# A change to a kernel

A Trainium2 kernel in Tile. Each change is traced through the code before it is run; then its result is given, and at the end why.

## The inputs

From the reference program:

~~~python
D_MODEL = 1024
BATCH = 1
SEQ = 2048
DEPTH = 1
N_MIXERS = 3
N_RWKV = (DEPTH + 2) // N_MIXERS
N_RET = (DEPTH + 1) // N_MIXERS
N_MOBA = DEPTH // N_MIXERS
RWKV_HEAD = 64
RWKV_HEADS = D_MODEL // RWKV_HEAD
RWKV_DECAY_LORA = 64
RWKV_AAA_LORA = 64
RWKV_GATE_LORA = 160
RWKV_GN_EPS = 64e-5
RET_HEADS = 4
RET_QK_DIM = D_MODEL // RET_HEADS
RET_V_DIM = 2 * D_MODEL // RET_HEADS
RET_CHUNK = 128
RET_ROPE_BASE = 10000.0
RET_GN_EPS = 1e-5
MOBA_HEADS = 16
MOBA_HEAD_DIM = D_MODEL // MOBA_HEADS
MOBA_BLOCK = 256
MOBA_TOPK = 3
MOBA_Q_CHUNK = 16
FFN_DIM = 2816
CONV_WIDTH = 3
LN_EPS = 1e-5
DEEPNORM_ALPHA = (2 * DEPTH) ** 0.25
DEEPNORM_BETA = (8 * DEPTH) ** -0.25
kernel_name = 'hybrid_rwkv7_retnet_moba_convffn'
~~~

The reference program's inputs, by name, type and shape:

~~~text
x: float32 [1, 2048, 1024]
rwkv_mix: float32 [1, 6, 1024]
rwkv_w_rkv: float32 [1, 3, 1024, 1024]
rwkv_w0: float32 [1, 1024]
rwkv_w1: float32 [1, 1024, 64]
rwkv_w2: float32 [1, 64, 1024]
rwkv_a0: float32 [1, 1024]
rwkv_a1: float32 [1, 1024, 64]
rwkv_a2: float32 [1, 64, 1024]
rwkv_g1: float32 [1, 1024, 160]
rwkv_g2: float32 [1, 160, 1024]
rwkv_k_k: float32 [1, 1024]
rwkv_k_a: float32 [1, 1024]
rwkv_r_k: float32 [1, 16, 64]
rwkv_gn_g: float32 [1, 1024]
rwkv_gn_b: float32 [1, 1024]
rwkv_w_o: float32 [1, 1024, 1024]
ret_w_in: float32 [0, 1024, 6144]
ret_gn_g: float32 [0, 2048]
ret_gn_b: float32 [0, 2048]
ret_w_o: float32 [0, 2048, 1024]
moba_w_qkv: float32 [0, 1024, 3072]
moba_w_o: float32 [0, 1024, 1024]
ffn_w_in: float32 [1, 1024, 5632]
ffn_conv_w: float32 [1, 3, 5632]
ffn_conv_b: float32 [1, 5632]
ffn_w_out: float32 [1, 2816, 1024]
ln1_g: float32 [1, 1024]
ln1_b: float32 [1, 1024]
ln2_g: float32 [1, 1024]
ln2_b: float32 [1, 1024]
~~~

## The kernel

This version passes the check below. Parts that the changes do not touch are left out, as marked.

~~~python
# ... lines 1 to 3 stand in the diff
import concourse.bass as bass
import concourse.tile as tile
from concourse import mybir
F32 = mybir.dt.float32
F32R = mybir.dt.float32r
I32 = mybir.dt.int32
AF = mybir.ActivationFunctionType
OP = mybir.AluOpType
PSUM = bass.MemoryType.PSUM
DRAM = bass.MemoryType.DRAM
T, D, FF = 2048, 1024, 2816
NT = T // 128
KD = D // 128
NF = FF // 128
ALPHA = 2.0 ** 0.25
CDEC = math.exp(-0.5) / 2.0
LN_EPS = 1e-5
# ... lines 21 to 26 stand in the diff
        self.ndma = 0
    def ld(self, out, in_):
        return self.nc.sync.dma_start(out, in_)
    st = ld
    def mv(self, out, in_):
        return self.nc.gpsimd.dma_start(out, in_)
    def split(self, H, L, x):
        self.nc.scalar.activation(H, x, AF.Copy)
        self.nc.vector.tensor_tensor(L, x, H, op=OP.subtract)
    def mm3(self, ps, lH, lL, rH, rL, start, stop):
        nc = self.nc
        nc.tensor.matmul(ps, lH, rH, start=start, stop=False)
        nc.tensor.matmul(ps, lH, rL, start=False, stop=False)
        nc.tensor.matmul(ps, lL, rH, start=False, stop=stop)
    def rsqrt(self, pool, out, x, n):
        nc = self.nc
        t = pool.tile([128, n], I32, name=f"rsi{n}")
        nc.vector.tensor_scalar(t, x.bitcast(I32), 1, None, op0=OP.arith_shift_right)
        y = pool.tile([128, n], F32, name=f"rsy{n}")
        nc.vector.tensor_scalar(y.bitcast(I32), t, -1.0, float(0x5F3759DF), op0=OP.mult, op1=OP.add)
        w = pool.tile([128, n], F32, name=f"rsw{n}")
        for i in range(3):
# ... lines 49 to 70 stand in the diff
            self.x1T = [dram.tile([128, KD, 512], F32, name=f"x1T_{b}") for b in range(T // 512)]
            self.ax1 = [dram.tile([128, D], F32, name=f"ax1_{t}") for t in range(NT)]
            self.NU = [dram.tile([64, 1024], F32, name=f"NU_{t}") for t in range(NT)]
            self.XD = [dram.tile([64, 1024], F32, name=f"XD_{t}") for t in range(NT)]
            top = ctx.enter_context(tc.tile_pool(name="top", bufs=1))
            self.ident = top.tile([128, 128], F32, name="ident")
            self.ld(self.ident, a["c_ident"])
            if "A" in phases:
                self.phase_a()
            if "S" in phases:
                self.phase_s()
            if "W" in phases:
                self.phase_w()
            if "F" in phases:
                self.phase_f()
    def phase_a(self):
        tc, nc, a = self.tc, self.nc, self.a
        with ExitStack() as ctx:
            E = lambda **kw: ctx.enter_context(tc.tile_pool(**kw))
            cst = E(name="a_cst", bufs=1)
            wp = E(name="a_w", bufs=1)
            xp = E(name="a_x", bufs=2)
            xh = E(name="a_xh", bufs=9)
            wk = E(name="a_wk", bufs=2)
            sm = E(name="a_sm", bufs=2)
            pg = E(name="a_pg", bufs=4, space=PSUM)
            ph = E(name="a_ph", bufs=1, space=PSUM)
            pl = E(name="a_pl", bufs=2, space=PSUM)
# ... lines 99 to 130 left out
            def prep(xx, xT, mi):
                us = []
                for u in range(4):
                    xi = xp.tile([128, 2, 256], F32, name="xi", bufs=3)
                    for j in range(2):
                        k = u * 2 + j
                        nc.vector.scalar_tensor_tensor(xi[:, j], xx[:, k], mix[:, mi, k:k + 1], xT[:, k, 1:257],
                                                       op0=OP.mult, op1=OP.add)
                    H = xh.tile([128, 2, 256], F32R, name="xiH")
                    L = xh.tile([128, 2, 256], F32R, name="xiL")
                    self.split(H, L, xi)
                    us.append((H, L))
                return us
            for sw, (q, wi, mm, ml) in enumerate((("k", 1, 2, 4), ("v", 2, 3, 5), ("r", 0, 0, 1))):
# ... lines 145 to 173 left out
                for g in range(T // 256):
# ... lines 175 to 206 left out
                            hs = sm.tile([128, 256], F32, name="hs", tag="sg")
# ... lines 208 to 216 left out
                    for h in range(2):
                        c = slice(h * 512, h * 512 + 512)
                        for tl in range(2):
                            t = g * 2 + tl
                            ts = slice(tl * 128, tl * 128 + 128)
                            ps = pg.tile([128, 512], F32, name="ps")
# ... lines 223 to 234 left out
                            W = lambda nm: wk.tile([128, 512], F32, name=nm, bufs=1 if nm == "e6" else None)
                            v8 = lambda ap: ap.rearrange("p (h i) -> p h i", i=64)
                            bc8 = lambda ap: ap.unsqueeze(2).to_broadcast([128, 8, 64])
                            TT = nc.vector.tensor_tensor
                            if q == "k":
# ... lines 240 to 243 left out
                                kp = W("e3")
# ... lines 245 to 248 left out
                                sq = W("e2")
                                nc.scalar.activation(sq, kr, AF.Square)
                                ss = sm.tile([128, 8], F32, name="ss")
                                nc.vector.tensor_reduce(ss, v8(sq), mybir.AxisListType.X, OP.add)
                                nc.vector.tensor_scalar(ss, ss, 1e-24, None, op0=OP.max)
                                rn = sm.tile([128, 8], F32, name="rn")
# ... lines 255 to 261 left out
                            elif q == "v":
                                mu = sm.tile([128, 8], F32, name="ss")
                                nc.vector.tensor_reduce(mu, v8(ps), mybir.AxisListType.X, OP.add)
                                nc.vector.tensor_scalar(mu, mu, 1.0 / 64, None, op0=OP.mult)
                                vc = W("e1")
                                TT(v8(vc), v8(ps), bc8(mu), op=OP.subtract)
                                self.st(self.S["vc", t, h], vc)
                                v = W("e2")
                                nc.scalar.activation(v, ps, AF.Copy)
                                self.st(self.S["v", t, h], v)
                                gt = W("e3")
                                nc.scalar.activation(gt, p2, AF.Copy)
                                self.st(self.S["gate", t, h], gt)
                                gg = W("e4")
                                TT(gg, p2, rows["gn_g"][:, c], op=OP.mult)
                                self.st(self.S["gateg", t, h], gg)
                            else:
                                th = W("e1")
                                nc.scalar.activation(th, p2, AF.Tanh, scale=0.5)
                                self.st(self.S["th", t, h], th)
                                r = W("e2")
                                nc.scalar.activation(r, ps, AF.Copy)
                                self.st(self.S["r", t, h], r)
                                kp, v, gt = W("e3"), W("e4"), W("e6")
                                self.ld(kp, self.S["kp", t, h])
                                self.ld(v, self.S["v", t, h])
                                self.ld(gt, self.S["gate", t, h])
                                w = W("e5")
                                TT(w, ps, rows["r_k"][:, c], op=OP.mult)
                                TT(w, w, kp, op=OP.mult)
                                sb = sbon[:, t, h * 8:h * 8 + 8]
                                nc.vector.tensor_reduce(sb, v8(w), mybir.AxisListType.X, OP.add)
                                TT(v8(w), v8(v), bc8(sb), op=OP.mult)
# ... lines 295 to 300 stand in the diff
            E = lambda **kw: ctx.enter_context(tc.tile_pool(**kw))
# ... lines 302 to 313 stand in the diff
                return t
            triI = const("c_triI", [128, 128])
            triE = const("c_triE", [128, 128])
            gmask = const("c_gmask", [128, 128])
            cols = const("c_cols", [128, 8])
            xui = const("c_xui", [128, 512])
            nbI, nbIn, nbE, sel = cols[:, 0:1], cols[:, 1:2], cols[:, 2:3], cols[:, 3:5]
            XTs = []
            for i in range(2):
                x = cst.tile([128, 2, 8, 64], F32, name=f"XT{i}")
                nc.vector.memset(x, 0.0)
                XTs.append(x)
            es = lambda e: slice(64 * e, 64 * e + 64)
            eo = lambda tl: tl.rearrange("q (p e) i -> q p e i", e=2)
# ... lines 328 to 521 stand in the diff
        for h in range(2):
            nc.vector.bn_stats(st[:, h], x[:, h * 512:(h + 1) * 512])
        mv = sm.tile([128, 2], F32, name="bmv")
        nc.vector.bn_aggr(mv, st)
        ve = sm.tile([128, 1], F32, name="bve")
        nc.vector.tensor_scalar(ve, mv[:, 1:2], LN_EPS, None, op0=OP.add)
        rs = sm.tile([128, 1], F32, name="brs")
        self.rsqrt(sm, rs, ve, 1)
        nc.vector.tensor_scalar(out, x, mv[:, 0:1], rs, op0=OP.subtract, op1=OP.mult)
    def phase_w(self):
        tc, nc, a = self.tc, self.nc, self.a
        with ExitStack() as ctx:
            E = lambda **kw: ctx.enter_context(tc.tile_pool(**kw))
            cst = E(name="w_cst", bufs=1)
            wk = E(name="w_wk", bufs=2)
            sm = E(name="w_sm", bufs=2)
            pw = E(name="w_pw", bufs=4, space=PSUM)
            pz = E(name="w_pz", bufs=4, space=PSUM)
            TT = nc.vector.tensor_tensor
            gb = cst.tile([128, 2, KD], F32, name="ln1gb")
            self.ld(gb, a["ln1c"])
            ag, ab = cst.tile([128, D], F32, name="ag"), cst.tile([128, D], F32, name="ab")
            for dst, nm in ((ag, "ln1_g"), (ab, "ln1_b")):
                s = wk.tile([128, D], F32, name="wst")
                self.ld(s, bc_rows(a[nm]))
                nc.scalar.activation(dst, s, AF.Copy, scale=ALPHA)
            WH, WL = cst.tile([128, KD, D], F32R, name="woH"), cst.tile([128, KD, D], F32R, name="woL")
            for k in range(KD):
                s = wk.tile([128, D], F32, name="wst")
                self.ld(s, a["w_o"][k * 128:(k + 1) * 128])
# ... lines 552 to 559 stand in the diff
                for u in range(2):
                    ps = pw.tile([128, 4, 128], F32, name="tr")
                    for j in range(4):
                        k = u * 4 + j
                        nc.tensor.transpose(ps[:, j], yg[:, k * 128:(k + 1) * 128], self.ident)
                    self.split(yH[:, u * 4:u * 4 + 4], yL[:, u * 4:u * 4 + 4], ps)
                xr = wk.tile([128, D], F32, name="xr")
                for h in range(2):
                    c = slice(h * 512, h * 512 + 512)
                    z = pz.tile([128, 512], F32, name="z")
                    for k in range(KD):
                        self.mm3(z, yH[:, k], yL[:, k], WH[:, k, c], WL[:, k, c], k == 0, k == KD - 1)
                    nc.vector.scalar_tensor_tensor(xr[:, c], xt[:, c], ALPHA, z, op0=OP.mult, op1=OP.add)
                xn = wk.tile([128, D], F32, name="xn")
                self.ln(sm, xn, xr)
                xT = wk.tile([128, KD, 128], F32, name="x1Ts")
                for u in range(2):
                    ps = pw.tile([128, 4, 128], F32, name="tr")
                    for j in range(4):
                        k = u * 4 + j
                        nc.tensor.transpose(ps[:, j], xn[:, k * 128:(k + 1) * 128], self.ident)
                    for j in range(4):
                        k = u * 4 + j
                        nc.scalar.activation(xT[:, k], ps[:, j], AF.Identity, bias=gb[:, 1, k:k + 1],
                                             scale=gb[:, 0, k:k + 1])
                self.st(self.x1T[t // 4][:, :, (t % 4) * 128:(t % 4) * 128 + 128], xT)
                ax = wk.tile([128, D], F32, name="ax")
                TT(ax, xn, ag, op=OP.mult)
                TT(ax, ax, ab, op=OP.add)
                self.st(self.ax1[t], ax)
    def phase_f(self):
        tc, nc, a = self.tc, self.nc, self.a
        with ExitStack() as ctx:
            E = lambda **kw: ctx.enter_context(tc.tile_pool(**kw))
# ... lines 594 to 598 left out
            wk = E(name="f_wk", bufs=2)
            sm = E(name="f_sm", bufs=2)
            pu = E(name="f_pu", bufs=4, space=PSUM)
            po = E(name="f_po", bufs=4, space=PSUM)
            TT = nc.vector.tensor_tensor
# ... lines 604 to 611 left out
            for B in range(T // 512):
# ... lines 613 to 629 left out
                for f in range(NF):
                    cv = []
                    for j, fc in enumerate((f, NF + f)):
# ... lines 633 to 636 left out
                        ps = pu.tile([128, 512], F32, name="ps")
                        for k in range(KD):
                            self.mm3(ps, H[:, k], L[:, k], xs[k][0], xs[k][1], k == 0, k == KD - 1)
                        hb = wk.tile([128, 514], F32, name="hb")
# ... lines 641 to 681 left out
    kp = lambda w: w.reshape(KD, 128, -1).transpose(1, 0, 2)
# ... lines 683 to 736 left out
~~~

## The check

Each version is built for the chip and then run in the instruction-level simulator with its race detector on. The run must end, and the outputs must be finite and agree with the reference within bounds. A version can fail by a data race, a semaphore race, a deadlock, NaN or inf, wrong values, a read of memory that it has not written, or a refusal by the build. The simulator fills memory that was never written with NaN and refuses most reads of bytes that still belong to an earlier tile. Tile gives a tile its slot at its first write; tiles of one tag take their slots in the order in which the code first writes them, while other ready work may be reordered; a deadlock over slots is found when the kernel is built. The race detector takes semaphore waits and drains, with what follows from them, as order. Queue order serves between TensorE's matmuls and transposes, except in the row-tile case below; on another engine it does not order a compute instruction's write after an earlier compute instruction's read, whatever the distance. It also counts as data races, when nothing orders them, two engines on one PSUM bank and 32-partition quadrant, reads included; two matmuls from different row tiles of one tiling mode into one bank and quadrant; and two Pool instructions in which different Q7 cores both read or both write the same 16 partitions, the cores being counted from each operand's start partition. A wait on an engine's compute instruction covers its earlier compute instructions. Most reads of SBUF or PSUM bytes last written under another tensor's name are refused, padding included.

## Change 1, to the kernel above

~~~diff
--- before.py
+++ after.py
@@ -1,3 +1,4 @@
+import heapq
 import math
 from contextlib import ExitStack
 import numpy as np
@@ -21,6 +22,69 @@
 GN_EPS = 64e-5
 def bc_rows(ap, n=128):
     return bass.AP(tensor=ap.tensor, offset=ap.offset, ap=[[0, n], [1, ap.shape[-1]]])
+class Node:
+    __slots__ = ("eng", "dur", "lat", "prio", "fn", "deps", "take", "give", "left", "outs", "start")
+class Plan:
+    def __init__(self, slots):
+        self.free = dict(slots)
+        self.nodes = []
+    def add(self, eng, dur, prio, fn, deps=(), take=(), give=(), lat=None):
+        n = Node()
+        n.eng, n.dur, n.prio, n.fn = eng, dur, prio, fn
+        n.lat = {"PE": 0.2, "ACT": 0.25, "DVE": 0.13, "SP": 2.3}[eng] if lat is None else lat
+        n.take, n.give = take, give
+        n.deps = [d for d in deps if d is not None]
+        n.outs, n.left, n.start = [], len(n.deps), None
+        for d in n.deps:
+            d.outs.append(n)
+        self.nodes.append(n)
+        return n
+    def order(self):
+        ready = {}
+        for i, n in enumerate(self.nodes):
+            if not n.left:
+                heapq.heappush(ready.setdefault(n.eng, []), (n.prio, i, n))
+        idx = {id(n): i for i, n in enumerate(self.nodes)}
+        ev, now, busy, out, cnt = [], 0.0, {}, [], 0
+        while len(out) < len(self.nodes):
+            for eng, q in ready.items():
+                if busy.get(eng, 0.0) > now + 1e-9:
+                    continue
+                skipped = []
+                while q:
+                    x = heapq.heappop(q)
+                    n = x[2]
+                    need = {}
+                    for s in n.take:
+                        need[s] = need.get(s, 0) + 1
+                    if all(self.free[s] >= c for s, c in need.items()):
+                        for s in n.take:
+                            self.free[s] -= 1
+                        n.start = now
+                        busy[eng] = now + n.dur
+                        out.append(n)
+                        cnt += 1
+                        heapq.heappush(ev, (now + n.dur, cnt, "e", n))
+                        cnt += 1
+                        heapq.heappush(ev, (now + n.dur + n.lat, cnt, "d", n))
+                        break
+                    skipped.append(x)
+                for x in skipped:
+                    heapq.heappush(q, x)
+            if not ev:
+                raise RuntimeError(f"no group can start: {self.free}")
+            now = ev[0][0]
+            while ev and ev[0][0] <= now + 1e-9:
+                _, _, kind, n = heapq.heappop(ev)
+                if kind == "d":
+                    for s in n.give:
+                        self.free[s] += 1
+                    for m in n.outs:
+                        m.left -= 1
+                        if not m.left:
+                            heapq.heappush(ready.setdefault(m.eng, []), (m.prio, idx[id(m)], m))
+        self.span = now
+        return out
 class K:
     def __init__(self, tc, a, dbg=None):
         self.tc, self.nc, self.a, self.dbg = tc, tc.nc, a, dbg
@@ -49,22 +113,22 @@
             nc.vector.tensor_tensor(w, y, y, op=OP.mult)
             nc.vector.scalar_tensor_tensor(w, w, -0.5, x, op0=OP.mult, op1=OP.mult)
             nc.vector.scalar_tensor_tensor(out if i == 2 else y, w, 1.5, y, op0=OP.add, op1=OP.mult)
-    def run(self, phases="ASWF"):
+    def run(self, phases="ASWF", scratch=None):
         tc, nc, a = self.tc, self.nc, self.a
         with ExitStack() as ctx:
             dram = ctx.enter_context(tc.tile_pool(name="dram", bufs=1, space=DRAM))
-            self.dram = dram
             self.S = {}
+            mk = scratch or (lambda shape, name: dram.tile(shape, F32, name=name))
             for t in range(NT):
-                for q in ("vc", "v", "gate", "yg"):
-                    self.S[q, t] = dram.tile([128, D], F32, name=f"{q}_{t}")
-                self.S["gs", t] = dram.tile([128, 2, D], F32, name=f"gs_{t}")
+                for q in ("vc", "v", "gate", "Y"):
+                    self.S[q, t] = mk([128, D], f"{q}_{t}")
+                self.S["gs", t] = mk([128, 2, D], f"gs_{t}")
                 for h in range(2):
-                    self.S["in", t, h] = dram.tile([128, 5, 512], F32, name=f"in_{t}_{h}")
+                    self.S["in", t, h] = mk([128, 5, 512], f"in_{t}_{h}")
                     for i, q in enumerate(("r", "kp", "kkn", "b", "th")):
                         self.S[q, t, h] = self.S["in", t, h][:, i]
                     c = slice(h * 512, h * 512 + 512)
-                    for q in ("vc", "v", "gate", "yg"):
+                    for q in ("vc", "v", "gate", "Y"):
                         self.S[q, t, h] = self.S[q, t][:, c]
                     self.S["gateg", t, h] = self.S["gs", t][:, 0, c]
                     self.S["svbg", t, h] = self.S["gs", t][:, 1, c]
@@ -295,6 +359,9 @@
                                 TT(w, w, rows["gn_b"][:, c], op=OP.add)
                                 TT(w, w, gt, op=OP.mult)
                                 self.st(self.S["svbg", t, h], w)
+    TS = dict(T=31.0, lds=-14.0, hs=8.0, inv=17.0, mrg=45.0, uv=30.0, st=50.0, cs=9.0,
+              slots=dict(lds=2, pw=4, P=2, Pi=2, Pe=2, AR=3, BKn=3, Gm=3, PC=3, BKT=2, NUs=2, XU=2, XT=2, X11=1, mp=1,
+                         FT=1, UV=2, pc=3, Yt=2))
     def phase_s(self):
         tc, nc, a = self.tc, self.nc, self.a
         with ExitStack() as ctx:
@@ -302,12 +369,17 @@
             cst = E(name="s_cst", bufs=1)
             ldp = E(name="s_ld", bufs=2)
             wk = E(name="s_wk", bufs=2)
+            ch3 = E(name="s_ch3", bufs=3)
             ch2 = E(name="s_ch2", bufs=2)
             sm = E(name="s_sm", bufs=2)
             pw = E(name="s_pw", bufs=4, space=PSUM)
-            pc = E(name="s_pc", bufs=4, space=PSUM)
+            pm = E(name="s_pm", bufs=1, space=PSUM)
+            pc = E(name="s_pc", bufs=3, space=PSUM)
             TT = nc.vector.tensor_tensor
             CP = lambda out, in_, **kw: nc.scalar.activation(out, in_, AF.Copy, **kw)
+            MM = lambda out, l, r, **kw: nc.tensor.matmul(out, l, r, **{**dict(start=True, stop=True), **kw},
+                                                          skip_group_check=True)
+            ctx.enter_context(tc.manual_schedule())
             def const(nm, shape):
                 t = cst.tile(shape, F32, name=nm)
                 self.ld(t, a[nm])
@@ -328,194 +400,275 @@
             gm4 = gmask.unsqueeze(1).to_broadcast([128, 4, 128])
             st = {"S0": sm.tile([128, 8, 64], F32, name="state")}
             nc.vector.memset(st["S0"], 0.0)
-            LQ = ("r", "kp", "kkn", "b", "th")
             V = {}
-            def prep(t):
+            o = self.TS
+            pl = self.plan = Plan(o["slots"])
+            def tile_of(t, name, pool, shape, **kw):
+                V[t][name] = pool.tile(shape, F32, name=name, **kw)
+                return V[t][name]
+            prevS = None
+            for t in range(NT):
                 v = V[t] = {}
-                AR = v["AR"] = ch2.tile([128, 2, 8, 2, 64], F32, name="AR")
-                BKn = v["BKn"] = ch2.tile([128, 2, 16, 64], F32, name="BKn")
-                Gm = v["Gm"] = ch2.tile([128, 2, 2, 8, 128], F32, name="Gm")
-                UV = v["UV"] = ch2.tile([128, 2, 16, 64], F32, name="UV")
-                PC = v["PC"] = sm.tile([128, 8, 2], F32, name="PC")
-                pcp = pw.tile([128, 8, 2], F32, name="pcp", tag="pw")
-                lds = []
+                b = t * o["T"]
+                P = lambda off, b=b: b + off
+                grams, pcs, ars = [], [], {}
                 for h in range(2):
-                    l = ldp.tile([128, 5, 512], F32, name="lds")
-                    self.ld(l, self.S["in", t, h])
-                    lds.append({q: l[:, i] for i, q in enumerate(LQ)})
-                for c in range(2):
-                    src = self.S["vc", t][64 * c:64 * c + 64].rearrange("t (p e i) -> t p e i", e=2, i=64)
+                    hb = b + h * o["hs"]
+                    first = ("AR", "BKn", "Gm", "PC") if h == 0 else ()
+                    def f_load(t=t, h=h):
+                        l = tile_of(t, f"l{h}", ldp, [128, 5, 512], tag="lds")
+                        self.ld(l, self.S["in", t, h])
+                    n_l = pl.add("SP", 0.5, hb + o["lds"], f_load, take=("lds",), lat=5.2)
+                    def f_cs(t=t, h=h, tri=None, nm=None):
+                        ps = tile_of(t, nm, pw, [128, 512], tag="pw")
+                        MM(ps, tri, V[t][f"l{h}"][:, 4])
+                    n_ci = pl.add("PE", 0.86, hb, lambda f=f_cs: f(tri=triI, nm="csI"), [n_l], take=("pw",))
+                    n_ce = pl.add("PE", 0.86, hb + 0.1, lambda f=f_cs: f(tri=triE, nm="csE"), [n_l], take=("pw",))
+                    def f_exp(t=t, nm=None, src=None, bias=None, sc=None):
+                        x = tile_of(t, nm, wk, [128, 512])
+                        nc.scalar.activation(x, V[t][src], AF.Exp, bias=bias, scale=sc)
+                    n_P = pl.add("ACT", 0.57, hb + 0.2, lambda f=f_exp: f(nm="P", src="csI", bias=nbI, sc=-CDEC),
+                                 [n_ci], take=("P",))
+                    n_Pe = pl.add("ACT", 0.57, hb + 0.3, lambda f=f_exp: f(nm="Pe", src="csE", bias=nbE, sc=-CDEC),
+                                  [n_ce], take=("Pe",), give=("pw",))
+                    n_Pi = pl.add("ACT", 0.57, hb + 0.4, lambda f=f_exp: f(nm="Pi", src="csI", bias=nbIn, sc=CDEC),
+                                  [n_ci, n_P], take=("Pi",), give=("pw",))
+                    def f_alloc(t=t):
+                        tile_of(t, "AR", ch3, [128, 2, 8, 2, 64])
+                        tile_of(t, "BKn", ch3, [128, 2, 16, 64])
+                        tile_of(t, "Gm", ch3, [128, 2, 2, 8, 128])
+                        tile_of(t, "PC", sm, [128, 8, 2], bufs=3)
+                    def f_M(t=t, h=h, first=h == 0, f_alloc=f_alloc):
+                        l = V[t][f"l{h}"]
+                        if first:
+                            f_alloc()
+                        TT(l[:, 2], l[:, 2], V[t]["Pe"], op=OP.mult)
+                    def f_R(t=t, h=h):
+                        l = V[t][f"l{h}"]
+                        TT(l[:, 0], l[:, 0], V[t]["P"], op=OP.mult)
+                    n_M = pl.add("DVE", 0.6, hb + 0.5, f_M, [n_Pe], take=first, give=("Pe",))
+                    if h == 0:
+                        n_alloc = n_M
+                    n_R = pl.add("DVE", 0.6, hb + 0.6, f_R, [n_P])
+                    def f_pcp(t=t, h=h):
+                        pcp = tile_of(t, "pcp", pw, [128, 4, 2], tag="pw")
+                        for p in range(4):
+                            MM(pcp[:, p, :], V[t]["P"][:, p * 128:(p + 1) * 128], sel)
+                    n_pp = pl.add("PE", 0.4, hb + 0.7, f_pcp, [n_P, n_R], take=("pw",), give=("P",))
+                    def f_pc(t=t, h=h):
+                        CP(V[t]["PC"][:, 4 * h:4 * h + 4], V[t]["pcp"])
+                    pcs.append(pl.add("ACT", 0.1, hb + 0.8, f_pc, [n_pp, n_alloc], give=("pw",)))
+                    evs = []
+                    trs = []
+                    for i, n_x in ((0, n_M), (1, n_R)):
+                        def f_tr(t=t, h=h, i=i):
+                            l = V[t][f"l{h}"]
+                            ps = tile_of(t, f"tr{i}", pw, [128, 4, 2, 64], tag="pw")
+                            for p in range(4):
+                                nc.tensor.transpose(ps[:, p].rearrange("q c t -> q (c t)"),
+                                                    l[:, 2 - 2 * i, p * 128:(p + 1) * 128], self.ident)
+                        def f_ar(t=t, h=h, i=i):
+                            CP(V[t]["AR"][:, :, 4 * h:4 * h + 4, i].rearrange("q c p t -> q p c t"), V[t][f"tr{i}"],
+                               scale=1.0 if i else -1.0)
+                        n_t = pl.add("PE", 0.44, hb + 0.9 + 0.3 * i, f_tr, [n_x], take=("pw",))
+                        trs.append(n_t)
+                        evs.append(pl.add("ACT", 0.48, hb + 1.0 + 0.3 * i, f_ar, [n_t, n_alloc], give=("pw",)))
+                    ars[h] = evs
+                    n_bks = []
+                    for c in range(2):
+                        for part in range(2):
+                            def f_bk(t=t, h=h, c=c, part=part):
+                                l = V[t][f"l{h}"]
+                                pe8 = lambda ap, e: ap[es(c)].rearrange("t (p e i) -> t p e i", e=2, i=64)[:, :, e]
+                                dst = eo(V[t]["BKn"][:, c, 8 * h:8 * h + 8])
+                                for e in range(2):
+                                    rows = es(1 - e) if part else es(e)
+                                    TT(dst[rows, :, e], pe8(l[:, 1 if part else 3], e), pe8(V[t]["Pi"], e), op=OP.mult)
+                            last = c == 1 and part == 1
+                            n_bks.append(pl.add("DVE", 0.67, hb + 1.1 + c, f_bk, [n_Pi, n_alloc, n_R, n_M] +
+                                                (n_bks + trs if last else []), give=("Pi", "lds") if last else ()))
+                        def f_tb(t=t, h=h, c=c):
+                            ps = tile_of(t, f"tb{c}", pw, [128, 4, 128], tag="pw")
+                            for p in range(4):
+                                hd = 8 * h + 2 * p
+                                nc.tensor.transpose(ps[:, p], V[t]["BKn"][:, c, hd:hd + 2].rearrange("q e i -> q (e i)"),
+                                                    self.ident)
+                        def f_bt(t=t, h=h, c=c):
+                            x = tile_of(t, f"BKT{c}", wk, [128, 4, 128], tag="BKT")
+                            CP(x, V[t][f"tb{c}"])
+                        n_tb = pl.add("PE", 0.44, hb + 2.0 + c, f_tb, n_bks[2 * c:2 * c + 2], take=("pw",))
+                        n_bt = pl.add("ACT", 0.48, hb + 2.1 + c, f_bt, [n_tb], take=("BKT",), give=("pw",))
+                        gs = []
+                        for e in range(2):
+                            def f_g(t=t, h=h, c=c, e=e):
+                                G = tile_of(t, f"G{c}{e}", pw, [128, 4, 128], tag="pw")
+                                for p in range(4):
+                                    MM(G[:, p], V[t][f"BKT{c}"][es(e), p],
+                                       V[t]["AR"][es(e), c, 4 * h + p].rearrange("q a t -> q (a t)"))
+                            def f_gm(t=t, h=h, c=c, e=e):
+                                TT(V[t]["Gm"][:, e, c, 4 * h:4 * h + 4], V[t][f"G{c}{e}"], gm4, op=OP.mult)
+                            n_g = pl.add("PE", 0.87, hb + 2.2 + c + 0.1 * e, f_g, [n_bt] + evs + gs, take=("pw",),
+                                         give=("BKT",) if e else ())
+                            gs.append(n_g)
+                            grams.append(pl.add("DVE", 0.74, hb + 2.3 + c + 0.1 * e, f_gm, [n_g], give=("pw",)))
+                ib = b + o["inv"]
+                def f_nu(t=t):
                     for e in range(2):
-                        self.ld(eo(UV[:, c])[es(1 - e), :, e], src[:, :, e])
-                for h in range(2):
-                    l = lds[h]
-                    csI = pw.tile([128, 512], F32, name="csI", tag="pw")
-                    nc.tensor.matmul(csI, triI, l["th"], start=True, stop=True)
-                    csE = pw.tile([128, 512], F32, name="csE", tag="pw")
-                    nc.tensor.matmul(csE, triE, l["th"], start=True, stop=True)
-                    P = wk.tile([128, 512], F32, name="P")
-                    nc.scalar.activation(P, csI, AF.Exp, bias=nbI, scale=-CDEC)
-                    Pi = wk.tile([128, 512], F32, name="Pi")
-                    nc.scalar.activation(Pi, csI, AF.Exp, bias=nbIn, scale=CDEC)
-                    Pe = wk.tile([128, 512], F32, name="Pe")
-                    nc.scalar.activation(Pe, csE, AF.Exp, bias=nbE, scale=-CDEC)
-                    for p in range(4):
-                        nc.tensor.matmul(pcp[:, 4 * h + p, :], P[:, p * 128:(p + 1) * 128], sel, start=True, stop=True,
-                                         skip_group_check=True)
-                    M = wk.tile([128, 512], F32, name="M")
-                    TT(M, l["kkn"], Pe, op=OP.mult)
-                    R = wk.tile([128, 512], F32, name="R")
-                    TT(R, l["r"], P, op=OP.mult)
-                    pe8 = lambda ap, e: ap.rearrange("t (p e i) -> t p e i", e=2, i=64)[:, :, e]
-                    for c in range(2):
-                        rows = slice(64 * c, 64 * c + 64)
-                        dst = eo(BKn[:, c, 8 * h:8 * h + 8])
-                        for e in range(2):
-                            TT(dst[es(e), :, e], pe8(l["b"][rows], e), pe8(Pi[rows], e), op=OP.mult)
-                            TT(dst[es(1 - e), :, e], pe8(l["kp"][rows], e), pe8(Pi[rows], e), op=OP.mult)
-                    for i, (src, sc) in enumerate(((M, -1.0), (R, 1.0))):
-                        ps = pw.tile([128, 4, 128], F32, name="tr", tag="pw")
-                        for p in range(4):
-                            nc.tensor.transpose(ps[:, p], src[:, p * 128:(p + 1) * 128], self.ident)
-                        for c in range(2):
-                            CP(AR[:, c, 4 * h:4 * h + 4, i], ps[:, :, 64 * c:64 * c + 64], scale=sc)
-                    for c in range(2):
-                        ps = pw.tile([128, 4, 128], F32, name="tr", tag="pw")
-                        for p in range(4):
-                            hd = 8 * h + 2 * p
-                            nc.tensor.transpose(ps[:, p], BKn[:, c, hd:hd + 2].rearrange("q e i -> q (e i)"), self.ident)
-                        BKT = wk.tile([128, 4, 128], F32, name="BKT")
-                        CP(BKT, ps)
-                        for e in range(2):
-                            G = pw.tile([128, 4, 128], F32, name="G", tag="pw")
-                            for p in range(4):
-                                nc.tensor.matmul(G[:, p], BKT[es(e), p],
-                                                 AR[es(e), c, 4 * h + p].rearrange("q a t -> q (a t)"),
-                                                 start=True, stop=True, skip_group_check=True)
-                            TT(Gm[:, c, e, 4 * h:4 * h + 4], G, gm4, op=OP.mult)
-                CP(PC, pcp)
-            def inv(t):
-                v = V[t]
-                Gm, XT = v["Gm"], XTs[t % 2]
-                v["XT"] = XT
-                for e in range(2):
-                    for bk in range(2):
-                        o = 64 * e + 32 * bk
-                        for c in range(2):
-                            u = ((e * 2 + bk) * 2 + c) * 8
-                            self.mv(self.NU[t][u:u + 8].rearrange("p (s i) -> s p i", i=32),
-                                    Gm[o:o + 32, c, e, :, 32 * bk:32 * bk + 32])
-                NUs = ch2.tile([128, 32, 32], F32, name="NUs")
-                for e in range(2):
-                    self.mv(NUs[es(e)], self.NU[t].rearrange("u (s i) -> u s i", i=32))
-                XU = ch2.tile([128, 16, 32], F32, name="XU")
-                CP(XU.rearrange("q m t -> q (m t)"), xui)
+                        for bk in range(2):
+                            r, u = 64 * e + 32 * bk, (e * 2 + bk) * 16
+                            self.ld(self.NU[t][u:u + 16].rearrange("u (s i) -> s u i", i=32),
+                                    V[t]["Gm"][r:r + 32, e, :, :, 32 * bk:32 * bk + 32].rearrange("s c p i -> s (c p) i"))
+                def f_nus(t=t):
+                    x = tile_of(t, "NUs", ch2, [128, 32, 32])
+                    for e in range(2):
+                        self.ld(x[es(e)], self.NU[t].rearrange("u (s i) -> u s i", i=32))
+                def f_xu(t=t):
+                    x = tile_of(t, "XU", ch2, [128, 16, 32])
+                    CP(x.rearrange("q m t -> q (m t)"), xui)
+                n_nu = pl.add("SP", 2.0, ib, f_nu, grams, lat=2.5)
+                n_ns = pl.add("SP", 1.0, ib, f_nus, [n_nu], take=("NUs",), lat=3.0)
+                n_xu = pl.add("ACT", 0.52, ib, f_xu, [n_nu], take=("XU",))
+                prev = [n_ns, n_xu]
                 for s in range(31):
                     m, n = s // 2 + 1, 31 - s
-                    tmp = sm.tile([128, 144], F32, name="itmp")
-                    tv = tmp[:, :m * n].rearrange("q (m n) -> q m n", n=n)
-                    TT(tv, XU[:, 0:m, s:s + 1].to_broadcast([128, m, n]),
-                       NUs[:, s:s + 1, s + 1:32].to_broadcast([128, m, n]), op=OP.mult)
-                    TT(XU[:, 0:m, s + 1:32], XU[:, 0:m, s + 1:32], tv, op=OP.add)
-                for e in range(2):
-                    self.mv(self.XD[t].rearrange("u (m e t) -> u m e t", e=2, t=32)[:, :, e], XU[es(e)])
-                for e in range(2):
-                    for bk in range(2):
-                        o = 64 * e + 32 * bk
-                        for c in range(2):
-                            u = ((e * 2 + bk) * 2 + c) * 8
-                            self.mv(XT[o:o + 32, c, :, 32 * bk:32 * bk + 32],
-                                    self.XD[t][u:u + 8].rearrange("p (i t) -> i p t", t=32))
+                    def f_mul(t=t, s=s, m=m, n=n):
+                        tmp = sm.tile([128, 144], F32, name="itmp")
+                        V[t]["tv"] = tmp[:, :m * n].rearrange("q (m n) -> q m n", n=n)
+                        TT(V[t]["tv"], V[t]["XU"][:, 0:m, s:s + 1].to_broadcast([128, m, n]),
+                           V[t]["NUs"][:, s:s + 1, s + 1:32].to_broadcast([128, m, n]), op=OP.mult)
+                    def f_add(t=t, s=s, m=m):
+                        x = V[t]["XU"][:, 0:m, s + 1:32]
+                        TT(x, x, V[t]["tv"], op=OP.add)
+                    d = 0.07 + 0.00104 * m * n
+                    n1 = pl.add("DVE", d, ib + 0.5 * s, f_mul, prev)
+                    prev = [pl.add("DVE", d, ib + 0.5 * s + 0.2, f_add, [n1], give=("NUs",) if s == 30 else ())]
+                def f_xd(t=t):
+                    for e in range(2):
+                        self.ld(self.XD[t].rearrange("u (m e t) -> u m e t", e=2, t=32)[:, :, e], V[t]["XU"][es(e)])
+                def f_xt(t=t):
+                    XT = V[t]["XT"] = XTs[t % 2]
+                    for e in range(2):
+                        for bk in range(2):
+                            r, u = 64 * e + 32 * bk, (e * 2 + bk) * 16
+                            self.ld(XT[r:r + 32, :, :, 32 * bk:32 * bk + 32].rearrange("s c p i -> s (c p) i"),
+                                    self.XD[t][u:u + 16].rearrange("u (i t) -> i u t", t=32))
+                n_xd = pl.add("SP", 1.0, ib + 16, f_xd, prev, give=("XU",), lat=2.7)
+                n_xt = pl.add("SP", 2.0, ib + 16, f_xt, [n_xd], take=("XT",), lat=2.5)
+                def f_x11(t=t):
+                    x = tile_of(t, "X11", wk, [128, 2, 8, 32], bufs=1)
+                    nc.vector.transpose(x, V[t]["XT"][:, :, :, 0:32])
+                def f_m1(t=t):
+                    mp = tile_of(t, "mp1", pm, [128, 2, 8, 32], tag="mp")
+                    for c in range(2):
+                        for p in range(8):
+                            for e in range(2):
+                                r = 64 * e
+                                MM(mp[r + 32:r + 64, c, p], V[t]["Gm"][r:r + 32, e, c, p, 32:64],
+                                   V[t]["X11"][r:r + 32, c, p], tile_position=(r, r + 32))
+                def f_ft(t=t):
+                    FT = tile_of(t, "FT", wk, [128, 2, 8, 32], bufs=1)
+                    for e in range(2):
+                        r = 64 * e + 32
+                        CP(FT[r:r + 32], V[t]["mp1"][r:r + 32])
+                def f_m2(t=t):
+                    mp = tile_of(t, "mp2", pm, [128, 2, 8, 32], tag="mp")
+                    for c in range(2):
+                        for p in range(8):
+                            for e in range(2):
+                                r = 64 * e
+                                MM(mp[r:r + 32, c, p], V[t]["FT"][r + 32:r + 64, c, p],
+                                   V[t]["XT"][r + 32:r + 64, c, p, 32:64], tile_position=(r + 32, r))
+                def f_x12(t=t):
+                    for e in range(2):
+                        r = 64 * e
+                        CP(V[t]["XT"][r:r + 32, :, :, 32:64], V[t]["mp2"][r:r + 32])
+                def f_ga(t=t):
+                    for e in range(2):
+                        CP(V[t]["Gm"][es(e), e, :, :, 0:64], V[t]["AR"][es(e), :, :, 0])
+                mb = b + o["mrg"]
+                n_x11 = pl.add("DVE", 0.6, mb, f_x11, [n_xt], take=("X11",))
+                n_m1 = pl.add("PE", 1.4, mb, f_m1, [n_x11], take=("mp",), give=("X11",))
+                n_ft = pl.add("ACT", 0.96, mb, f_ft, [n_m1], take=("FT",), give=("mp",))
+                n_m2 = pl.add("PE", 1.4, mb, f_m2, [n_ft], take=("mp",), give=("FT",))
+                n_x12 = pl.add("ACT", 0.96, mb, f_x12, [n_m2], give=("mp",))
+                n_ga = pl.add("ACT", 1.9, mb + 0.5, f_ga, [n_m1, n_nu])
+                def f_uv(t=t):
+                    UV = tile_of(t, "UV", ch2, [128, 2, 16, 64])
+                    for c in range(2):
+                        src = self.S["vc", t][64 * c:64 * c + 64].rearrange("t (p e i) -> t p e i", e=2, i=64)
+                        for e in range(2):
+                            self.ld(eo(UV[:, c])[es(1 - e), :, e], src[:, :, e])
+                n_uv = pl.add("SP", 2.0, b + o["uv"], f_uv, take=("UV",), lat=3.5)
                 for c in range(2):
-                    X11 = wk.tile([128, 8, 32], F32, name="X11")
-                    nc.vector.transpose(X11, XT[:, c, :, 0:32])
-                    FT = wk.tile([128, 8, 32], F32, name="FT")
-                    mp = pw.tile([128, 8, 32], F32, name="mp", tag="pw")
-                    for p in range(8):
+                    sb = b + o["st"] + c * o["cs"]
+                    def f_s0(t=t, c=c):
                         for e in range(2):
-                            o = 64 * e
-                            nc.tensor.matmul(mp[o + 32:o + 64, p], Gm[o:o + 32, c, e, p, 32:64], X11[o:o + 32, p],
-                                             start=True, stop=True, skip_group_check=True, tile_position=(o, o + 32))
-                    for e in range(2):
-                        o = 64 * e + 32
-                        CP(FT[o:o + 32], mp[o:o + 32])
-                    mp = pw.tile([128, 8, 32], F32, name="mp", tag="pw")
-                    for p in range(8):
+                            CP(eo(V[t]["UV"][:, c])[es(e), :, e], st["S0"][es(e)])
+                    def f_z(t=t, c=c):
+                        Z = tile_of(t, "Z", pc, [128, 8, 64], tag="pc")
+                        for p in range(8):
+                            for e in range(2):
+                                MM(Z[es(e), p], V[t]["Gm"][:, e, c, p, 0:64], V[t]["UV"][:, c, 2 * p + e])
+                    def f_zs(t=t):
+                        x = tile_of(t, "Zs", wk, [128, 8, 64])
+                        CP(x, V[t]["Z"])
+                    def f_sa(t=t, c=c):
+                        SA = tile_of(t, "SA", pc, [128, 8, 64], tag="pc")
+                        for p in range(8):
+                            for e in range(2):
+                                MM(SA[es(e), p], V[t]["XT"][es(e), c, p], V[t]["Zs"][es(e), p])
+                    def f_su(t=t, c=c):
                         for e in range(2):
-                            o = 64 * e
-                            nc.tensor.matmul(mp[o:o + 32, p], FT[o + 32:o + 64, p], XT[o + 32:o + 64, c, p, 32:64],
-                                             start=True, stop=True, skip_group_check=True, tile_position=(o + 32, o))
-                    for e in range(2):
-                        o = 64 * e
-                        CP(XT[o:o + 32, c, :, 32:64], mp[o:o + 32])
-                    for e in range(2):
-                        CP(Gm[es(e), c, e, :, 0:64], v["AR"][es(e), c, :, 0])
-            def steps(t):
-                v = V[t]
-                AR, BKn, Gm, UV, XT, PC = (v[n] for n in ("AR", "BKn", "Gm", "UV", "XT", "PC"))
-                Yt = v["Yt"] = ch2.tile([128, 16, 64], F32, name="Yt")
-                for c in range(2):
-                    S0, U = st["S0"], UV[:, c]
-                    for e in range(2):
-                        CP(eo(U)[es(e), :, e], S0[es(e)])
-                    Z = pc.tile([128, 8, 64], F32, name="Z", tag="pc")
-                    for p in range(8):
+                            CP(eo(V[t]["UV"][:, c])[es(e), :, e], V[t]["SA"][es(e)])
+                    def f_y1(t=t, c=c):
+                        Y = tile_of(t, f"Y{c}", pc, [128, 8, 64], tag="pc")
+                        for p in range(8):
+                            for e in range(2):
+                                MM(Y[es(e), p], V[t]["AR"][es(e), c, p, 1], st["S0"][es(e), p], start=p == 0, stop=False)
+                    def f_ds(t=t, c=c):
+                        dS = tile_of(t, "dS", pc, [128, 8, 64], tag="pc")
+                        for p in range(8):
+                            for e in range(2):
+                                MM(dS[es(e), p], V[t]["BKn"][:, c, 2 * p + e], V[t]["UV"][:, c, 2 * p + e])
+                    def f_w(t=t, c=c):
+                        x = tile_of(t, "stmp", sm, [128, 8, 64], bufs=1)
+                        TT(x, V[t]["dS"], st["S0"], op=OP.add)
+                    def f_s1(t=t, c=c):
+                        st["S0"] = sm.tile([128, 8, 64], F32, name="state")
+                        TT(st["S0"], V[t]["stmp"], V[t]["PC"][:, :, c:c + 1].to_broadcast([128, 8, 64]), op=OP.mult)
+                    def f_y2(t=t, c=c):
+                        for p in range(8):
+                            for e in range(2):
+                                MM(V[t][f"Y{c}"][es(e), p], V[t]["Gm"][:, e, c, p, 64:128], V[t]["UV"][:, c, 2 * p + e],
+                                   start=False, stop=p == 7)
+                    def f_yt(t=t, c=c):
+                        if c == 0:
+                            tile_of(t, "Yt", ch2, [128, 16, 64])
                         for e in range(2):
-                            nc.tensor.matmul(Z[es(e), p], Gm[:, c, e, p, 0:64], U[:, 2 * p + e],
-                                             start=True, stop=True, skip_group_check=True)
-                    Zs = wk.tile([128, 8, 64], F32, name="Zs")
-                    CP(Zs, Z)
-                    SA = pc.tile([128, 8, 64], F32, name="SA", tag="pc")
-                    for p in range(8):
-                        for e in range(2):
-                            nc.tensor.matmul(SA[es(e), p], XT[es(e), c, p], Zs[es(e), p], start=True, stop=True,
-                                             skip_group_check=True)
-                    for e in range(2):
-                        CP(eo(U)[es(e), :, e], SA[es(e)])
-                    dS = pc.tile([128, 8, 64], F32, name="dS", tag="pc")
-                    for p in range(8):
-                        for e in range(2):
-                            nc.tensor.matmul(dS[es(e), p], BKn[:, c, 2 * p + e], U[:, 2 * p + e], start=True,
-                                             stop=True, skip_group_check=True)
-                    Y = pc.tile([128, 8, 64], F32, name="Y", tag="pc")
-                    for p in range(8):
-                        for e in range(2):
-                            nc.tensor.matmul(Y[es(e), p], AR[es(e), c, p, 1], S0[es(e), p], start=p == 0,
-                                             stop=False, skip_group_check=True)
-                    for p in range(8):
-                        for e in range(2):
-                            nc.tensor.matmul(Y[es(e), p], Gm[:, c, e, p, 64:128], U[:, 2 * p + e],
-                                             start=False, stop=p == 7, skip_group_check=True)
-                    w = sm.tile([128, 8, 64], F32, name="stmp")
-                    TT(w, dS, S0, op=OP.add)
-                    st["S0"] = sm.tile([128, 8, 64], F32, name="state")
-                    TT(st["S0"], w, PC[:, :, c:c + 1].to_broadcast([128, 8, 64]), op=OP.mult)
-                    for e in range(2):
-                        CP(eo(Yt)[64 * c:64 * c + 64, :, e], Y[es(e)])
-            def outp(t):
-                Yt = V.pop(t)["Yt"]
-                gs = ldp.tile([128, 2, D], F32, name="l_gs")
-                self.ld(gs, self.S["gs", t])
-                v16 = lambda ap: ap.rearrange("q (h i) -> q h i", i=64)
-                sq = wk.tile([128, 16, 64], F32, name="sq", bufs=1)
-                nc.scalar.activation(sq, Yt, AF.Square)
-                ss = sm.tile([128, 16], F32, name="ss")
-                nc.vector.tensor_reduce(ss, sq, mybir.AxisListType.X, OP.add)
-                nc.vector.tensor_scalar(ss, ss, 1.0 / 64, GN_EPS, op0=OP.mult, op1=OP.add)
-                rn = sm.tile([128, 16], F32, name="rn")
-                self.rsqrt(sm, rn, ss, 16)
-                TT(Yt, Yt, rn.unsqueeze(2).to_broadcast([128, 16, 64]), op=OP.mult)
-                TT(Yt, Yt, v16(gs[:, 0]), op=OP.mult)
-                TT(Yt, Yt, v16(gs[:, 1]), op=OP.add)
-                self.mv(self.S["yg", t], Yt.rearrange("q h i -> q (h i)"))
-            prep(0)
-            inv(0)
-            for t in range(NT):
-                if t + 1 < NT:
-                    prep(t + 1)
-                    inv(t + 1)
-                steps(t)
-                outp(t)
+                            CP(eo(V[t]["Yt"])[es(c), :, e], V[t][f"Y{c}"][es(e)])
+                    pre = prevS or []
+                    n_s0 = pl.add("ACT", 1.04, sb, f_s0, pre + [n_uv])
+                    n_z = pl.add("PE", 1.27, sb, f_z, [n_s0, n_ga], take=("pc",))
+                    n_zs = pl.add("ACT", 0.48, sb, f_zs, [n_z], give=("pc",))
+                    n_sa = pl.add("PE", 1.27, sb, f_sa, [n_zs, n_x12], take=("pc",), give=("XT",) if c else ())
+                    n_su = pl.add("ACT", 0.96, sb, f_su, [n_sa], give=("pc",))
+                    n_ds = pl.add("PE", 1.27, sb, f_ds, [n_su], take=("pc",))
+                    n_y1 = pl.add("PE", 1.27, sb + 4, f_y1, pre + evs + ars[0], take=("pc",))
+                    n_w = pl.add("DVE", 0.74, sb, f_w, [n_ds], give=("pc",))
+                    n_s1 = pl.add("DVE", 0.6, sb, f_s1, [n_w, n_y1, n_s0] + pcs)
+                    n_y2 = pl.add("PE", 1.27, sb + 4.5, f_y2, [n_su, n_y1], give=("AR", "BKn", "Gm", "PC", "UV") if c else ())
+                    n_yt = pl.add("ACT", 0.96, sb + 5, f_yt, [n_y2], take=() if c else ("Yt",), give=("pc",))
+                    prevS = [n_s1]
+                    if c:
+                        n_y2.deps.append(n_s1)
+                        n_s1.outs.append(n_y2)
+                        n_y2.left += 1
+                def f_st(t=t):
+                    self.ld(self.S["Y", t], V[t]["Yt"].rearrange("q h i -> q (h i)"))
+                    del V[t]
+                pl.add("SP", 0.5, sb + 6, f_st, [n_yt], give=("Yt",), lat=3.0)
+            for n in pl.order():
+                n.fn()
     def ln(self, sm, out, x):
         nc = self.nc
         st = sm.tile([128, 2, 6], F32, name="bst")
@@ -552,8 +705,20 @@
                 self.split(WH[:, k], WL[:, k], s)
             for t in range(NT):
                 yg = wk.tile([128, D], F32, name="yg")
-                for h in range(2):
-                    self.ld(yg[:, h * 512:(h + 1) * 512], self.S["yg", t, h])
+                self.ld(yg, self.S["Y", t])
+                gs = wk.tile([128, 2, D], F32, name="gs")
+                self.ld(gs, self.S["gs", t])
+                v16 = lambda ap: ap.rearrange("q (h i) -> q h i", i=64)
+                sq = wk.tile([128, D], F32, name="sq")
+                nc.scalar.activation(sq, yg, AF.Square)
+                ss = sm.tile([128, 16], F32, name="ss")
+                nc.vector.tensor_reduce(ss, v16(sq), mybir.AxisListType.X, OP.add)
+                nc.vector.tensor_scalar(ss, ss, 1.0 / 64, GN_EPS, op0=OP.mult, op1=OP.add)
+                rn = sm.tile([128, 16], F32, name="rn")
+                self.rsqrt(sm, rn, ss, 16)
+                TT(v16(yg), v16(yg), rn.unsqueeze(2).to_broadcast([128, 16, 64]), op=OP.mult)
+                TT(yg, yg, gs[:, 0], op=OP.mult)
+                TT(yg, yg, gs[:, 1], op=OP.add)
                 xt = wk.tile([128, D], F32, name="xt")
                 self.ld(xt, a["x"][t * 128:(t + 1) * 128])
                 yH, yL = wk.tile([128, KD, 128], F32R, name="yH"), wk.tile([128, KD, 128], F32R, name="yL")
~~~

### Trace

1. Hunks in order.
- `import heapq` and classes `Node`, `Plan`: a host-side list scheduler that counts slots per tag and returns an emission order.
- `run`: a `scratch` argument, and DRAM `yg` renamed `Y`.
- `TS`: priorities and slot counts.
- `phase_s` pools: new `ch3` (3 bufs) and `pm` (1 PSUM buf); `pc` goes from 4 to 3; `manual_schedule` is entered.
- The body of `phase_s`: closures stored as nodes; tiles found by name through `V[t][name]`; `Gm` changes from [c, e] to [e, c]; DMAs move to the sync queue; r and kkn are scaled in place in `lds`.
- `phase_w`: the norm of the state output moves here and reads `Y` and `gs`.

2. PSUM space. `pw` 4, `pm` 1 and `pc` 3 make 8 banks. [128,512] F32 is 2 KiB, one bank; `mp` [128,2,8,32] is 512 words, also one. It fits.

3. DRAM names. The Y writer is `self.ld(self.S["Y", t], ...)` over all 1024 columns. Phase W reads `self.S["Y", t]` whole. `gs` is written in phase A by halves `gateg` and `svbg`, and read as [128,2,D]. Every byte has a writer under the same tensor.

4. Gm order. `f_gm` writes `Gm[:, e, c, 4h:4h+4]`. `f_nu`, `f_m1`, `f_ga`, `f_z` and `f_y2` index [e, c, p]. `f_nu` sends (c p) as 16 units from u=(e*2+bk)*16, and `f_xt` reads back the same 16 units. The index change agrees throughout.

5. Row tiles. In `f_m1`, e=0 uses row 0 and writes partitions 32..63, while e=1 uses row 64 and writes 96..127: one bank, different quadrants. `f_m2` writes 0..31 and 64..95. The Trainium skill's PSUM page treats different quadrants of one bank as free of collision. `f_g` with e=0 and e=1 uses separate `pw` tiles, and two live tiles never share a bank. These close.

6. Name keys. `tile_of(t, name, ...)` stores into `V[t][name]`. The load uses `f"l{h}"`, with h. But `f_cs` uses `nm="csI"` and `"csE"`, and `f_exp` uses `"P"`, `"Pe"`, `"Pi"`: no h. Both halves of one t share the entry. The lookup `V[t][src]` happens when `n.fn()` runs, which is in emission order. Question: can h=1 emit `csI` before h=0 has emitted its last reader `Pi`? No dependency joins the halves: `n_ci` has deps `[n_l]` only, and priority is compared only among nodes that are ready. The order must be run by hand.

7. `order()`, SP at the start. Nodes without deps are the loads and the `n_uv` nodes.
- 0.0: load h0 of t=0 (priority -14), duration 0.5, latency 5.2, done at 5.7.
- 0.5: load h1 (priority -6), done at 6.2. Both `lds` slots are now taken.
- 1.0: the loads of t=1 (17, 25) are skipped for lack of slots; `n_uv` of t=0 (30) starts, duration 2.0, latency 3.5, done at 6.5.

8. PE and ACT for t=0.
- 5.7: PE starts `n_ci` h0, ends 6.56, done 6.76.
- 6.5: ACT is idle. `n_s0` of c=0 has `pre=[]` and only `n_uv`, so it starts (1.04) and ends 7.54.
- 6.56: PE has `n_ce` h0 (0.1) and `n_ci` h1 (8.0); it takes `n_ce` h0, which ends 7.42, done 7.62.
- 7.42: PE free. `n_pp` h0 needs `n_R`, which needs `n_P`, not yet emitted. Ready are `n_ci` h1 and `n_ce` h1. `pw` has 4-2=2 free, so `n_ci` h1 is appended to `out`.
- 7.54: ACT starts `n_P` h0, ends 8.11, done 8.36.
- 8.11: ACT starts `n_Pe` h0, ends 8.68.
- 8.28: PE emits `n_ce` h1, after `n_Pe` h0, so that name is still right for h0.
- 8.68: ACT starts `n_Pi` h0 (0.4), whose deps `n_ci` and `n_P` are done.

The emission order is therefore ci h0, s0, ce h0, ci h1, P h0, Pe h0, ce h1, Pi h0.

9. Consequence. When `n_ci` h1 runs, `V[0]["csI"]` becomes the sum over `l1[:, 4]`, the second 512 channels. Then `n_P` h0 runs `nc.scalar.activation(x, V[t][src], AF.Exp, bias=bias, scale=sc)` with `src="csI"` and reads the h1 tile. `n_Pi` h0 does the same. Heads 0..7 get the decay of heads 8..15 in P and Pi. `n_Pe` h0 still has its own csE. So M carries the right exclusive decay while R, PC and BKn carry another head's.

10. Does the removal of `n_s0` from ACT change this? With ACT idle at 6.76, P h0 would start then and be done at 7.58, so Pi h0 could start no sooner than 7.58, still after `n_ci` h1 at 7.42. The misread of csI by Pi stands on this count as well. Step 8 is the order for t=0, and the order is computed on the host, so it is the same on every build.

11. Does it become a race or an unwritten read instead? The tile object read is a real one, written earlier in the emission by `n_ci` h1, so Tile's tracking orders the ScalarE read after the matmul. The h0 csI tile simply has no reader. Its slot is free from Tile's view after its writer, earlier than the plan assumes. The h1 tile's readers (P and Pi of h0, then P and Pi of h1) all come out before later `pw` takers that need its slot: the plan returns it only at Pi h1's completion, and Pi h0 precedes P h1 on ACT by priority (0.4 against 8.2). No cycle follows.

12. Other shared names. `Pi` is read by four `f_bk` of h0, the last of them held for `trs`; `n_Pi` h1 has a second slot and may be emitted before it, a further misread of the same kind. `Z`, `Zs`, `SA` and `dS` are chained through `prevS`, so those names hold. `n_y2` for c=1 waits for `n_s1`, so the give of PC follows its readers.

13. Kind of failure. `th` is a tanh, so cs is bounded by the chunk length and CDEC is about 0.30; the exponentials stay finite. With a mismatched P and Pi the products no longer cancel, so gram entries and state are wrong by factors. Overflow through the recurrence across 32 chunks is possible, depending on how far the halves' decays differ; the inputs' values are not shown. The output norm per head absorbs large finite scales.

14. Weighing. The unkeyed `csI` lookup is certain on the printed schedule and met at t=0. The forecast is finite but wrong values, with inf or NaN as the second possibility; nothing printed points to a race, a deadlock or a refusal.

Verdict before the run: it gives wrong values (chance of passing: 6 in 100).

### Result

The version produced NaN or inf.

~~~text
NonfiniteError: itmp_8674 has 57 nonfinite elements, 0.3274356617647059%
~~~

## Trying a fix

Steps 6 to 9 and 12 found it: `itmp` multiplies `XU` by `NUs`, cut from grams built with the other half's `csI` or `Pi`. 57 of 17408 elements (128 by 136, m=8, n=17, s=14) overflowed. Every per-half tile name needs h; tags must stay shared.

~~~diff
--- before.py
+++ after.py
@@ -421,11 +421,11 @@
                     n_l = pl.add("SP", 0.5, hb + o["lds"], f_load, take=("lds",), lat=5.2)
                     def f_cs(t=t, h=h, tri=None, nm=None):
-                        ps = tile_of(t, nm, pw, [128, 512], tag="pw")
+                        ps = tile_of(t, f"{nm}{h}", pw, [128, 512], tag="pw")
                         MM(ps, tri, V[t][f"l{h}"][:, 4])
                     n_ci = pl.add("PE", 0.86, hb, lambda f=f_cs: f(tri=triI, nm="csI"), [n_l], take=("pw",))
                     n_ce = pl.add("PE", 0.86, hb + 0.1, lambda f=f_cs: f(tri=triE, nm="csE"), [n_l], take=("pw",))
-                    def f_exp(t=t, nm=None, src=None, bias=None, sc=None):
-                        x = tile_of(t, nm, wk, [128, 512])
-                        nc.scalar.activation(x, V[t][src], AF.Exp, bias=bias, scale=sc)
+                    def f_exp(t=t, h=h, nm=None, src=None, bias=None, sc=None):
+                        x = tile_of(t, f"{nm}{h}", wk, [128, 512], tag=nm)
+                        nc.scalar.activation(x, V[t][f"{src}{h}"], AF.Exp, bias=bias, scale=sc)
                     n_P = pl.add("ACT", 0.57, hb + 0.2, lambda f=f_exp: f(nm="P", src="csI", bias=nbI, sc=-CDEC),
                                  [n_ci], take=("P",))
@@ -443,8 +443,8 @@
                         if first:
                             f_alloc()
-                        TT(l[:, 2], l[:, 2], V[t]["Pe"], op=OP.mult)
+                        TT(l[:, 2], l[:, 2], V[t][f"Pe{h}"], op=OP.mult)
                     def f_R(t=t, h=h):
                         l = V[t][f"l{h}"]
-                        TT(l[:, 0], l[:, 0], V[t]["P"], op=OP.mult)
+                        TT(l[:, 0], l[:, 0], V[t][f"P{h}"], op=OP.mult)
                     n_M = pl.add("DVE", 0.6, hb + 0.5, f_M, [n_Pe], take=first, give=("Pe",))
                     if h == 0:
@@ -452,10 +452,10 @@
                     n_R = pl.add("DVE", 0.6, hb + 0.6, f_R, [n_P])
                     def f_pcp(t=t, h=h):
-                        pcp = tile_of(t, "pcp", pw, [128, 4, 2], tag="pw")
+                        pcp = tile_of(t, f"pcp{h}", pw, [128, 4, 2], tag="pw")
                         for p in range(4):
-                            MM(pcp[:, p, :], V[t]["P"][:, p * 128:(p + 1) * 128], sel)
+                            MM(pcp[:, p, :], V[t][f"P{h}"][:, p * 128:(p + 1) * 128], sel)
                     n_pp = pl.add("PE", 0.4, hb + 0.7, f_pcp, [n_P, n_R], take=("pw",), give=("P",))
                     def f_pc(t=t, h=h):
-                        CP(V[t]["PC"][:, 4 * h:4 * h + 4], V[t]["pcp"])
+                        CP(V[t]["PC"][:, 4 * h:4 * h + 4], V[t][f"pcp{h}"])
                     pcs.append(pl.add("ACT", 0.1, hb + 0.8, f_pc, [n_pp, n_alloc], give=("pw",)))
                     evs = []
@@ -464,10 +464,10 @@
                         def f_tr(t=t, h=h, i=i):
                             l = V[t][f"l{h}"]
-                            ps = tile_of(t, f"tr{i}", pw, [128, 4, 2, 64], tag="pw")
+                            ps = tile_of(t, f"tr{h}{i}", pw, [128, 4, 2, 64], tag="pw")
                             for p in range(4):
                                 nc.tensor.transpose(ps[:, p].rearrange("q c t -> q (c t)"),
                                                     l[:, 2 - 2 * i, p * 128:(p + 1) * 128], self.ident)
                         def f_ar(t=t, h=h, i=i):
-                            CP(V[t]["AR"][:, :, 4 * h:4 * h + 4, i].rearrange("q c p t -> q p c t"), V[t][f"tr{i}"],
+                            CP(V[t]["AR"][:, :, 4 * h:4 * h + 4, i].rearrange("q c p t -> q p c t"), V[t][f"tr{h}{i}"],
                                scale=1.0 if i else -1.0)
                         n_t = pl.add("PE", 0.44, hb + 0.9 + 0.3 * i, f_tr, [n_x], take=("pw",))
@@ -484,10 +484,10 @@
                                 for e in range(2):
                                     rows = es(1 - e) if part else es(e)
-                                    TT(dst[rows, :, e], pe8(l[:, 1 if part else 3], e), pe8(V[t]["Pi"], e), op=OP.mult)
+                                    TT(dst[rows, :, e], pe8(l[:, 1 if part else 3], e), pe8(V[t][f"Pi{h}"], e), op=OP.mult)
                             last = c == 1 and part == 1
                             n_bks.append(pl.add("DVE", 0.67, hb + 1.1 + c, f_bk, [n_Pi, n_alloc, n_R, n_M] +
                                                 (n_bks + trs if last else []), give=("Pi", "lds") if last else ()))
                         def f_tb(t=t, h=h, c=c):
-                            ps = tile_of(t, f"tb{c}", pw, [128, 4, 128], tag="pw")
+                            ps = tile_of(t, f"tb{h}{c}", pw, [128, 4, 128], tag="pw")
                             for p in range(4):
                                 hd = 8 * h + 2 * p
@@ -495,6 +495,6 @@
                                                     self.ident)
                         def f_bt(t=t, h=h, c=c):
-                            x = tile_of(t, f"BKT{c}", wk, [128, 4, 128], tag="BKT")
-                            CP(x, V[t][f"tb{c}"])
+                            x = tile_of(t, f"BKT{h}{c}", wk, [128, 4, 128], tag="BKT")
+                            CP(x, V[t][f"tb{h}{c}"])
                         n_tb = pl.add("PE", 0.44, hb + 2.0 + c, f_tb, n_bks[2 * c:2 * c + 2], take=("pw",))
                         n_bt = pl.add("ACT", 0.48, hb + 2.1 + c, f_bt, [n_tb], take=("BKT",), give=("pw",))
@@ -502,10 +502,10 @@
                         for e in range(2):
                             def f_g(t=t, h=h, c=c, e=e):
-                                G = tile_of(t, f"G{c}{e}", pw, [128, 4, 128], tag="pw")
+                                G = tile_of(t, f"G{h}{c}{e}", pw, [128, 4, 128], tag="pw")
                                 for p in range(4):
-                                    MM(G[:, p], V[t][f"BKT{c}"][es(e), p],
+                                    MM(G[:, p], V[t][f"BKT{h}{c}"][es(e), p],
                                        V[t]["AR"][es(e), c, 4 * h + p].rearrange("q a t -> q (a t)"))
                             def f_gm(t=t, h=h, c=c, e=e):
-                                TT(V[t]["Gm"][:, e, c, 4 * h:4 * h + 4], V[t][f"G{c}{e}"], gm4, op=OP.mult)
+                                TT(V[t]["Gm"][:, e, c, 4 * h:4 * h + 4], V[t][f"G{h}{c}{e}"], gm4, op=OP.mult)
                             n_g = pl.add("PE", 0.87, hb + 2.2 + c + 0.1 * e, f_g, [n_bt] + evs + gs, take=("pw",),
                                          give=("BKT",) if e else ())
~~~

Each half now reads its own sums, exponentials, transposes and grams, so P and Pi cancel again. The plan's nodes, priorities and slots are untouched, so its order stays the same. Tags `P`, `Pe` and `Pi` stay shared between the halves, so the space does not grow, and tile lifetimes now match the gives. The remaining risk is a race or a wrong value later in the inversion, merge or state steps, which the early stop hid. Chance of passing: 84 in 100.

The patched version passed the check.

The run confirms that the patched version passes the whole check; it was not run on a chip. The patch cures the fault: each half looks up its own tiles, while nodes, priorities, slots and tags stay, so no overlap is given up. The forecast's "P and Pi cancel again" is wrong for t=0: both came from h=1 there and already agreed, and the mismatch was `Pe` against `Pi`. The renames were not tested one by one, so the run does not show that "Every per-half tile name needs h".

## Why change 1 failed

The rule comes from the code: closures look tiles up in `V[t]` when `n.fn()` runs, in the order from `pl.order()`, so a key must separate all instances that can be open at once. Before the change, `csI`, `P` and `Pi` were Python locals, and one half's uses were emitted before the next half rebound them. On a chip the fault would do harm too: the emitted instructions themselves name the wrong operand tiles.

The trace in hindsight. Steps 6 to 10 reached the cause, and their times recount correctly. Step 6's "No dependency joins the halves" holds for `n_ci` and `n_ce` but is too wide: the copies into `PC` and `AR` and the `f_bk` nodes of h=1 wait for `n_alloc`, which is `n_M` of h=0. None of these orders `n_ci` of h=1 after `n_Pi` of h=0. Step 13 went wrong on the symptom: "the exponentials stay finite" was followed only to the state recurrence "across 32 chunks" and to the output norm. It never visited the 31 steps of `f_mul` and `f_add`, where `XU` entries multiply by `NUs` entries and are fed back, so an oversized entry can compound long before any norm. Step 9 already had the right `Pe` in `M` against the wrong `Pi` in `BKn`; `f_g` multiplies the two into the grams and `f_nu` sends part of those to the inversion. For t=0, step 13 also named the wrong pair with "a mismatched P and Pi". Step 14 then ranked inf second.

Step 12's second misread, `Pi` of h=0 replaced by that of h=1, has the same root. At t=0 it would change no values, since both come from the h=1 sums. The patched version has neither misread, because `csI` and `Pi` both carry h in their keys.

To carry over. When straight-line code becomes deferred closures in a planned order, check that each lookup key separates every instance that can be open at once. When a scale mismatch is found, follow it through any repeated multiplication before forecasting finite values.
